# A change to a kernel

A Trainium2 kernel in raw Bass for eight cores. Each change is traced through the code before it is run; then its result is given, and at the end why.

## The inputs

From the reference program:

~~~python
D_MODEL = 1024
BATCH = 32
SEQ = 2048
DEPTH = 1
DEC_BATCH = 32
DEC_SEQ = 16
PAST_LEN = 2048
CHUNK = 64
LRU_WIDTH = D_MODEL // 2
ATTN_WIDTH = D_MODEL - LRU_WIDTH
HEAD_DIM = 64
N_HEADS = ATTN_WIDTH // HEAD_DIM
N_LRU_BLOCKS = 8
LRU_BLOCK = LRU_WIDTH // N_LRU_BLOCKS
CONV_WIDTH = 4
LRU_C = 8.0
LEFT_CHUNKS = 8
BAND = (LEFT_CHUNKS + 1) * CHUNK
MAX_REL = 128
D_FF = ((8 * D_MODEL // 3 + 255) // 256) * 256
IN_COLS = 2 * LRU_WIDTH + 3 * ATTN_WIDTH
EPS = 1e-6
CACHE_ROWS = min(LEFT_CHUNKS * CHUNK, PAST_LEN)
def setup_inputs(seed: int = 0) -> dict:
    key = jax.random.key(seed)
    ks = jax.random.split(key, 24)
    f32 = jnp.float32
    def nrm(k, shape, s):
        return s * jax.random.normal(k, shape, f32)
    u = jax.random.uniform(ks[14], (DEPTH, LRU_WIDTH), f32, 0.9, 0.999)
    s = u ** (1.0 / LRU_C)
    lam = jnp.log(s) - jnp.log1p(-s)
    return {
        'x_prompt': nrm(ks[0], (BATCH, SEQ, D_MODEL), 1.0),
        'x_sample': nrm(ks[1], (DEC_BATCH, DEC_SEQ, D_MODEL), 1.0),
        'state_conv': nrm(ks[2], (DEPTH, DEC_BATCH, CONV_WIDTH - 1, LRU_WIDTH), 1.0),
        'state_lru': nrm(ks[3], (DEPTH, DEC_BATCH, LRU_WIDTH), 0.5),
        'cache_k': nrm(ks[4], (DEPTH, DEC_BATCH, CACHE_ROWS, N_HEADS, HEAD_DIM), 1.0),
        'cache_v': nrm(ks[5], (DEPTH, DEC_BATCH, CACHE_ROWS, N_HEADS, HEAD_DIM), 1.0),
        'norm_mix': 1.0 + nrm(ks[6], (DEPTH, D_MODEL), 0.05),
        'w_in': nrm(ks[7], (DEPTH, D_MODEL, IN_COLS), D_MODEL ** -0.5),
        'conv_w': nrm(ks[8], (DEPTH, CONV_WIDTH, LRU_WIDTH), CONV_WIDTH ** -0.5),
        'conv_b': nrm(ks[9], (DEPTH, LRU_WIDTH), 0.02),
        'lru_wa': nrm(ks[10], (DEPTH, N_LRU_BLOCKS, LRU_BLOCK, LRU_BLOCK), LRU_BLOCK ** -0.5),
        'lru_ba': nrm(ks[11], (DEPTH, LRU_WIDTH), 0.02),
        'lru_wx': nrm(ks[12], (DEPTH, N_LRU_BLOCKS, LRU_BLOCK, LRU_BLOCK), LRU_BLOCK ** -0.5),
        'lru_bx': nrm(ks[13], (DEPTH, LRU_WIDTH), 0.02),
        'lru_lambda': lam,
        'rel_bias': nrm(ks[15], (DEPTH, N_HEADS, 2 * MAX_REL + 1), 0.1),
        'norm_lru_out': 1.0 + nrm(ks[16], (DEPTH, LRU_WIDTH), 0.05),
        'norm_attn_out': 1.0 + nrm(ks[17], (DEPTH, ATTN_WIDTH), 0.05),
        'w_out': nrm(ks[18], (DEPTH, D_MODEL, D_MODEL), D_MODEL ** -0.5),
        'norm_ffn': 1.0 + nrm(ks[19], (DEPTH, D_MODEL), 0.05),
        'w_gate': nrm(ks[20], (DEPTH, D_MODEL, D_FF), D_MODEL ** -0.5),
        'w_up': nrm(ks[21], (DEPTH, D_MODEL, D_FF), D_MODEL ** -0.5),
        'w_down': nrm(ks[22], (DEPTH, D_FF, D_MODEL), D_FF ** -0.5),
        'norm_final': 1.0 + nrm(ks[23], (D_MODEL,), 0.05),
    }
~~~

## The kernel

This version passes the check below. Parts that the changes do not touch are left out, as marked.

~~~python
import numpy as np
from contextlib import ExitStack
import concourse.bass as bass
import concourse.mybir as mybir
from concourse.bass_utils import run_bass_kernel_spmd
F32 = mybir.dt.float32
BF16 = mybir.dt.bfloat16
AF = mybir.ActivationFunctionType
ALU = mybir.AluOpType
D = 1024
LW = 512
DFF = 2816
# ... lines 13 to 16 left out
NCD = dict(allow_slow_non_contiguous=True)
# ... lines 18 to 23 left out
B_GU = list(range(8, 19))
B_DN = list(range(19, 25))
NBLK = 25
NFW = 5
# ... lines 28 to 33 left out
def tiles_of(NSEQ, SEQ, NS, DSEQ):
    NT = SEQ // 512
    tiles = []
# ... lines 37 to 40 left out
    tiles.append(dict(kind="s", s=0, t=0, nb=1, nr=NS * DSEQ, ntok=NS * DSEQ, nseg=NS, L=DSEQ, last=True, row0=0,
                      woff=512, vblk=[4]))
# ... lines 43 to 56 left out
def rounds_of(T, NS):
# ... lines 58 to 61 left out
    for i, (m, hg, kb, fst, lst) in enumerate(us):
        if fst or len(out[-1]) == 3:
            out.append([])
        out[-1].append(i)
    return out + [[]]
def plan_of(T, NS):
    plan = [[] for _ in range(NSLOTS)]
    def put(s, *step):
        plan[s].append(step)
    prompt = T["kind"] == "p"
    for b in range(T["nb"]):
        put(11 + b, "sq1", b)
        put(12 + b, "xs1", b)
        put(14 + b, "t1", b)
    for i, m in enumerate(IN_ORDER[T["kind"]]):
        put(18 + i if prompt else 16 + i + 4 * (i >= 8), "in", m)
    for b in range(T["nb"]):
        put(34 + b if prompt else 24, "v", b)
        if T["last"]:
            put(19 + b if prompt else 24, "k", b)
    if prompt:
        for i in range(len(rounds_of(T, NS))):
            put(34 + i, "att", i)
        for m in range(4):
            put(39 + 4 * m, "sqA", m)
    else:
        for sq in range(NS):
            for half in range(2):
                put(25 + 7 * sq + half, "ckx", sq, half)
                put(26 + 7 * sq + half, "ck", sq, half)
            for i in range(4):
                put((28, 30, 31, 32)[i] + 7 * sq, "att", 4 * sq + i)
            put(29 + 7 * sq, "cv", sq, 0)
            put(30 + 7 * sq, "cv", sq, 1)
        put(54, "att", 4 * NS)
        put(55, "att", 4 * NS + 1)
        put(56, "sqA", 0)
    l = 0 if prompt else 10
    for pr in range(2):
        for q in range(2):
            c = 2 * pr + q
            put(l + (19, 29)[pr] + q, "conv", c)
            put(l + (21, 31)[pr] + q, "ucb", c)
            put(l + (21, 28)[pr] + q, "gelA", c)
            put(l + (23, 30)[pr] + q, "gelB", c)
            put(l + (24, 32)[pr] + q, "ga", c)
            put(l + (26, 34)[pr], "root", c)
# ... lines 109 to 114 stand in the diff
        put(s + 1, "yab", b)
        put(s + 2, "tA", b)
        put(s + 3, "o", b, 0)
        put(s + 4 if prompt else s + 3, "o", b, 1)
        put(s + 5, "sq2", b)
        put(s + 7, "xs2", b)
        put(s + 8, "t2", b)
    return plan
def build(NSEQ, SEQ, NS, DSEQ=16):
# ... lines 124 to 127 left out
    state_conv = dt("state_conv", [NS, 3, LW])
    state_lru = dt("state_lru", [NS, LW])
# ... lines 130 to 149 left out
    O = "ExternalOutput"
    y_prompt = dt("y_prompt", [NSEQ * SEQ, D], O)
    y_sample = dt("y_sample", [NS * DSEQ, D], O)
    prompt_conv = dt("prompt_conv", [NSEQ, 3, LW], O)
    prompt_lru = dt("prompt_lru", [NSEQ, LW], O)
    prompt_k = dt("prompt_k", [NSEQ, 512, 512], O)
    prompt_v = dt("prompt_v", [NSEQ, 512, 512], O)
    sample_conv = dt("sample_conv", [NS, 3, LW], O)
    sample_lru = dt("sample_lru", [NS, LW], O)
# ... lines 159 to 163 left out
    tiles = tiles_of(NSEQ, SEQ, NS, DSEQ)
    J = len(tiles)
    BLK, UN, GRP, KV, LAST = [0], [0], [0], [0], [0]
    for T in tiles:
        BLK.append(BLK[-1] + T["nb"])
        UN.append(UN[-1] + len(units_of(T, NS)))
# ... lines 170 to 175 stand in the diff
    mix = lambda p, s: plans[p][s] if p < J else []
    def chunk(j, s):
        return ("gu"[s % 2], s // 2) if s < 2 * NF else ("d", (s - 2 * NF) // 11, (s - 2 * NF) % 11)
    fturn, mturn, mpos, xturn, fn, mn, mlast = {}, {}, {}, {}, [0] * 4, [0] * 3, 0
# ... lines 180 to 190 left out
    for p in range(J + 2):
        for s in range(NSLOTS):
            now += 1
            if p >= 2 and s < tiles[p - 2]["nb"]:
                xturn["n3", p - 2, s] = len(xturn)
            if p < J and 5 <= s < 5 + tiles[p]["nb"]:
                xload_at[p, s - 5] = now
            if 1 <= p <= J:
                j, ck = p - 1, chunk(p - 1, s)
                if ck[0] in "gu":
                    take_f((ck[0], j, ck[1]), s % 4)
                    if ck[0] == "g":
                        f_loads.append([(j, "gu", ck[1]), ("u", j, ck[1]), now + 1])
                else:
                    if ck[2] == 0:
                        for b in range(tiles[j]["nb"]):
                            take_f(("d", j, ck[1], b), b)
                    if ck[2] % 2 == 0:
                        i = ck[2] // 2
                        f_loads.append([(j, "dn", ck[1], i), 10 * j + 5 * ck[1] + i + 1 if i < 5 else
                                        ("d", j, ck[1], tiles[j]["nb"] - 1), now + (1 if i < 5 else 0)])
            for step in mix(p, s):
                nbank = 3 if tiles[p]["kind"] == "p" else 2
                kind, a = step[0], step[1:]
                if kind in ("t1", "t2", "tA", "in", "v", "k", "ssl", "o", "ck"):
# ... lines 216 to 231 left out
                if kind == "o" and a == (0, 0):
                    for half in range(4):
                        m_loads.append([(p, "out", half), ("o", p, tiles[p]["nb"] - 1, 1)])
# ... lines 235 to 240 left out
    slot0 = xload_at[J - 1, 0] - 5
    order += [(slot0 + 5, -2, 0, ("state",))]
    for sq in range(NS):
        for half in range(2):
            order += [(slot0 + (28 + 7 * (sq - 1) + half if sq else 10), 2, half, ("ck", sq, half)),
                      (slot0 + (31 + 7 * (sq - 1) + half if sq else 10), 3, half, ("cv", sq, half))]
    order = [o[3] for o in sorted(order, key=lambda o: o[:3])]
    with ExitStack() as es:
        sb = lambda n, s, d=F32: es.enter_context(nc.sbuf_tensor(n, s, d))
        sem = lambda n: es.enter_context(nc.semaphore(n))
        fw = sb("fw", [128, NFW, 2048], BF16)
        mw = sb("mw", [128, NMW, 2048], BF16)
        X = sb("X", [128, 2, 4, D])
        actT = sb("actT", [128, 8, 512], BF16)
        ffnT = sb("ffnT", [128, 8, 512], BF16)
        hT = sb("hT", [128, NF, 512], BF16)
        tmp = sb("tmp", [128, 2, 4, 512])
        upre = sb("upre", [128, 4, 515])
        gbuf = sb("gbuf", [128, 4, 512])
        qT = sb("qT", [128, 8, 512], BF16)
        kT = sb("kT", [128, 4, 1024], BF16)
        vext = sb("vext", [128, 8, 8, 66], BF16)
        ucb = sb("ucb", [128, 2, 512], BF16)
        y2 = sb("y2", [128, 2, 512], BF16)
        pT = sb("pT", [128, 4, 512], BF16)
        ya = sb("ya", [128, 4, 512])
        yab = sb("yab", [128, 2, 512], BF16)
        xsb = sb("xsb", [128, 2, D], BF16)
        biasT = sb("biasT", [128, 3, 8, 128], BF16)
        biasN = sb("biasN", [64, 8, 64], BF16)
        scr = sb("scr", [128, 2, 512])
        gfin = sb("gfin", [128, D])
        gw = sb("gw", [128, 2, 4, 128], BF16)
        ident = sb("ident", [128, 128], BF16)
        ones = sb("ones", [128, 2], BF16)
# ... lines 276 to 282 stand in the diff
        psM = [pp("psM%d" % i) for i in range(3)]
        psO = pp("psO")
        CW = lambda j, c: cst[:, j * 4 + c: j * 4 + c + 1]
        CB = lambda c: cst[:, 16 + c: 17 + c]
# ... lines 287 to 294 left out
        with ExitStack() as es1:
# ... lines 296 to 302 left out
            u_misc, u_e0, u_e1, u_e2 = sem("u_misc"), sem("u_e0"), sem("u_e1"), sem("u_e2")
            u_stg, u_wsc = [sem("u_stg0"), sem("u_stg1")], [sem("u_wsc0"), sem("u_wsc1")]
            u_gst, u_mask, u_bn, u_id, u_half, u_lam, u_ext, u_b, u_cvt_act, u_cvt_dve = (
                sem("u_" + n) for n in ("gst", "mask", "bn", "id", "half", "lam", "ext", "b", "cvt_act", "cvt_dve"))
# ... lines 307 to 309 left out
            for blk in range(NBLK):
                n_stg[blk % 2] += 16 * (2 if blk in B_GU else 1)
                stg_at.append(n_stg[blk % 2])
                k = 1 if blk in B_DN else 4 if blk in B_OUT else 8
                parts.append(parts[-1] + k)
                act_at.append(sum(on_act(i) for i in range(parts[-1])))
                dve_at.append(parts[-1] - act_at[-1])
# ... lines 317 to 365 left out
            def _(sp):
                for gi, src in enumerate([norm_mix, norm_ffn]):
                    sp.dma_start(out=gains[:, gi, :], in_=src.rearrange("(k p) -> p k", p=128), **NCD).then_inc(u_misc, 16)
                sp.dma_start(out=gains[:, 2, 0:4], in_=norm_lru_out.rearrange("(k p) -> p k", p=128), **NCD).then_inc(u_misc, 16)
                sp.dma_start(out=gains[:, 2, 4:8], in_=norm_attn_out.rearrange("(k p) -> p k", p=128), **NCD).then_inc(u_misc, 16)
                sp.dma_start(out=cst[:, 0:16].rearrange("p (j c) -> p j c", j=4),
                             in_=conv_w.rearrange("j (c p) -> p j c", p=128), **NCD).then_inc(u_misc, 16)
                for col, src in [(16, conv_b), (20, lru_ba), (24, lru_bx), (36, lru_lambda)]:
                    sp.dma_start(out=cst[:, col:col + 4], in_=src.rearrange("(c p) -> p c", p=128), **NCD).then_inc(u_misc, 16)
                sp.dma_start(out=CBH, in_=bass.AP(tensor=rel_bias.tensor, offset=256, ap=[[0, 128], [257, 8]]),
                             **NCD).then_inc(u_misc, 16)
# ... lines 377 to 380 left out
                for g, src in enumerate([lru_wa, lru_wx]):
                    for n in range(8):
                        jj, hf = n // 2, n % 2
                        sp.dma_start(out=gst[hf * 64:(hf + 1) * 64, g, jj, hf * 64:(hf + 1) * 64],
                                     in_=src[n]).then_inc(u_misc, 16)
# ... lines 386 to 400 left out
                for blk in range(NBLK):
# ... lines 402 to 404 left out
                    for dst, src in sources(blk):
                        sp.dma_start(out=dst, in_=src).then_inc(u_stg[blk % 2], 16)
# ... lines 407 to 410 left out
            def _(g):
                g.memset(gst[:], 0.0).then_inc(u_gst, 1)
                g.memset(cst[:, 40:41], -0.5).then_inc(u_half, 1)
                g.memset(cst[:, 41:42], 0.5).then_inc(u_half, 1)
# ... lines 415 to 417 left out
                                base=0, channel_multiplier=1).then_inc(u_id, 1)
                g.memset(BNf[:], NEG).then_inc(u_bn, 1)
                g.memset(ones[:], 1.0).then_inc(u_half, 1)
                for blk in range(8):
# ... lines 422 to 427 stand in the diff
                g.memset(biasT[0:64, 0, :, 64:128], NEG).then_inc(u_mask, 1)
                g.wait_ge(u_b, 4)
                g.memset(biasT[64:128, 2, :, 0:64], NEG).then_inc(u_mask, 1)
                for blk in range(NBLK):
# ... lines 432 to 479 left out
                            a.activation(out=ov, in_=iv, func=AF.Copy,
                                         scale=1.0 if gain is None else gain).then_inc(u_cvt_act, 1)
        block = es.enter_context(nc.Block())
        s_f = [sem("f%d" % i) for i in range(NFW)]
# ... lines 484 to 492 stand in the diff
        m_filled = [sem("m_filled%d" % i) for i in range(3)]
        m_taken = [sem("m_taken%d" % i) for i in range(3)]
# ... lines 495 to 505 stand in the diff
        bank = lambda key: mturn[key][0]
        fbank = lambda key: fturn[key][0]
        V = lambda T, c, k: tmp[:, c % 2, k - 1, 0:T["ntok"]]
        yv = lambda c: gbuf[:, c, :].bitcast(BF16)[:, 0:512]
        def kvst(T, which, b):
            if which == "k":
                return ya[0:T["nr"], b, :]
            return upre[0:T["nr"], b, 3:515] if T["kind"] == "p" else ya[0:T["nr"], 3, :]
# ... lines 514 to 519 stand in the diff
            e.wait_ge(m_taken[mturn[key][0]], mturn[key][1] + 1)
        def wait_ffilled(e, key):
            e.wait_ge(f_filled[fturn[key][0]], fturn[key][1] + 1)
        def wait_ftaken(e, key):
# ... lines 524 to 533 left out
        def _(pe):
# ... lines 535 to 554 left out
            def feed_forward(j, s):
                T = tiles[j]
                nb, nr, TS, ck = T["nb"], T["nr"], slice(0, T["ntok"]), chunk(j, s)
                if ck[0] in "gu":
                    f = ck[1]
# ... lines 560 to 589 left out
            def project(p, T, m):
                TS = slice(0, T["ntok"])
# ... lines 592 to 612 left out
            def gates(p, T, c):
                TS = slice(0, T["ntok"])
# ... lines 615 to 619 left out
            def squares(p, T, pr):
                nr = T["nr"]
                pe.wait_ge(g_y2, 4 * p + 2 * pr + 2)
# ... lines 623 to 628 left out
            def scores(p, T, u):
                m, hg, kb, _, _ = units[p][u]
# ... lines 631 to 651 left out
            def values(p, T, u):
                m, hg, kb, fst, lst = units[p][u]
                if T["kind"] == "p":
                    nk, w, vb, o = 128, 128, (4 * T["t"] + m - 4 + kb) % 8, psO
                    if fst:
                        wait_taken(pe, ("v", p, m))
                        if GRP[p] + 2 * m + hg:
                            pe.wait_ge(d_fin, GRP[p] + 2 * m + hg)
                else:
                    nk, w, vb, o = 128 if m < NS else 64, 64, kb, (psO, psM[2])[hg]
                    if fst:
                        wait_taken(pe, ("v", p, 0))
                        pe.wait_ge(d_fin, GRP[p])
                        pe.wait_ge(m_taken[2], mn[2])
                    if m < NS:
                        pe.wait_ge(a_cv, 4 * m + kb + 1)
# ... lines 668 to 674 left out
            def attention(p, T, i):
# ... lines 676 to 682 left out
                for u in rounds[p][i]:
                    if T["kind"] == "s" and u % 8 == 0 and u < 8 * NS:
                        for half in range(2):
                            wait_taken(pe, ("ck", p, u // 8, half))
                    scores(p, T, u)
            def y_transposes(p, T, b):
                nr = T["nr"]
                pe.wait_ge(d_yab, BLK[p] + b + 1)
# ... lines 691 to 695 left out
            def out(p, T, b, half):
                nr = T["nr"]
                if b == 0 and half == 0:
                    pe.wait_ge(d_yl, 4 * p + 4)
# ... lines 700 to 711 left out
            for p in range(J + 1):
                for s in range(NSLOTS):
                    if p:
                        feed_forward(p - 1, s)
                    for kind, *a in mix(p, s):
# ... lines 717 to 727 left out
                        elif kind == "ck":
                            transposes(("ck", p, a[0], a[1]), d_ck, 2 * a[0] + a[1] + 1, 128)
# ... lines 730 to 735 left out
                        elif kind == "t2":
                            transposes(("t2", p, a[0]), d_xs2, BLK[p] + a[0] + 1, T["nr"])
        @block.scalar
        def _(a):
            def feed_forward(j, s):
                ck, TS = chunk(j, s), slice(0, tiles[j]["ntok"])
                if ck[0] == "g":
                    f = ck[1]
# ... lines 744 to 748 left out
            def square3(j, b):
                nr, q = tiles[j]["nr"], xturn["n3", j, b] % 2
# ... lines 751 to 753 left out
                a.activation(out=xsb[0:nr, q, :], in_=X[0:nr, j % 2, b, :], func=AF.Square,
                             accum_out=st[0:nr, SS3 + b:SS3 + b + 1]).then_inc(a_sq3, 1)
            def square1(p, T, b):
# ... lines 757 to 759 left out
                a.activation(out=xsb[0:nr, q, :], in_=X[0:nr, p % 2, b, :], func=AF.Square,
                             accum_out=st[0:nr, SS1 + b:SS1 + b + 1]).then_inc(a_sq1, 1)
            def evict(key, dst, n, nr, b):
                if b % 2 == 0:
                    t = bank(key)
                    wait_filled(a, key)
                    a.activation(out=dst[:, :, b * 128:b * 128 + nr], in_=bf8(t)[:, 0:n, 0:nr],
                                 func=AF.Copy).then_inc(m_taken[t], 1)
            def project(p, T, m):
                TS, c, t = slice(0, T["ntok"]), m % 4, bank(("in", p, m))
                wait_filled(a, ("in", p, m))
                if m < 4:
# ... lines 772 to 778 stand in the diff
                elif m < 8:
                    if p:
                        wait_filled(a, ("o", p - 1, tiles[p - 1]["nb"] - 1, 1))
                    a.activation(out=gbuf[:, c, TS], in_=psM[t][:, TS], func=AF.Copy).then_inc(m_taken[t], 1)
# ... lines 783 to 789 left out
            def rows(p, T, which, b):
                nr, t = T["nr"], bank((which, p, b))
                wait_filled(a, (which, p, b))
                if which == "v":
                    i = a.activation(out=vext[0:nr, T["vblk"][b], :, 0:64],
                                     in_=psM[t][0:nr, :].rearrange("p (h d) -> p h d", h=8), func=AF.Copy)
                    if not T["last"]:
                        i.then_inc(m_taken[t], 1)
                if T["last"]:
# ... lines 799 to 806 stand in the diff
                a.wait_ge(d_cv, 16 * p + 4 * c + 4)
                if c >= 2:
                    wait_filled(a, ("ga", p, c - 2, 1))
                a.activation(out=ucb[:, c % 2, TS], in_=V(T, c, 4), func=AF.Copy).then_inc(a_ucb, 1)
            def gelu_square(p, T, c):
                TS = slice(0, T["ntok"])
                wait_taken(a, ("in", p, 4 + c))
                if 4 * p + c - 1 > 0:
                    a.wait_ge(d_b, 4 * p + c - 1)
                a.activation(out=V(T, c, 1), in_=gbuf[:, c, TS], func=AF.Square).then_inc(a_gsq, 1)
            def gelu_tanh(p, T, c):
                a.wait_ge(g_g2, 4 * p + c + 1)
                a.activation(out=V(T, c, 1), in_=V(T, c, 1), func=AF.Tanh).then_inc(a_tg, 1)
            def gates(p, T, c):
                TS = slice(0, T["ntok"])
                tr, ti = bank(("ga", p, c, 0)), bank(("ga", p, c, 1))
                wait_filled(a, ("ga", p, c, 0))
                a.wait_ge(d_gl, 4 * p + c + 1)
# ... lines 825 to 827 left out
                if 4 * p + c - 1 > 0:
                    a.wait_ge(d_scan, 4 * p + c - 1)
# ... lines 830 to 838 left out
            def cached_keys(p, sq, half):
                t = bank(("ck", p, sq, half))
                wait_filled(a, ("ck", p, sq, half))
# ... lines 842 to 851 left out
            def exponentials(p, T, u):
# ... lines 853 to 858 left out
                else:
                    sv = psM[t][:].rearrange("p (j q) -> p j q", j=4)
                    pv = pT[:, U % 4, 0:256].rearrange("p (j q) -> p j q", j=4)
                    if m < NS:
                        a.wait_ge(g_z, u + 1)
# ... lines 864 to 869 left out
            def square_y(p, T, b):
                nr = T["nr"]
                a.wait_ge(d_fin, GRP[p] + 2 * b + 2)
                if BLK[p] + b >= 1:
                    a.wait_ge(a_sqA, BLK[p] + b)
                a.activation(out=yab[0:nr, b % 2, :], in_=ya[0:nr, b, :], func=AF.Square,
                             accum_out=st[0:nr, SSA + b:SSA + b + 1]).then_inc(a_sqA, 1)
            def square2(p, T, b):
# ... lines 878 to 881 left out
                a.activation(out=xsb[0:nr, q, :], in_=X[0:nr, p % 2, b, :], func=AF.Square,
                             accum_out=st[0:nr, SS2 + b:SS2 + b + 1]).then_inc(a_sq2, 1)
# ... lines 884 to 927 left out
        def _(v):
            def feed_forward(j, s):
                T, ck, TS = tiles[j], chunk(j, s), slice(0, tiles[j]["ntok"])
                nb, nr = T["nb"], T["nr"]
                if ck[0] == "u":
                    f = ck[1]
                    tg, tu, s0 = fbank(("g", j, f)), fbank(("u", j, f)), scr[:, f % 2, TS]
                    v.wait_ge(a_tanh, NF * j + f + 1)
                    v.scalar_tensor_tensor(out=s0, in0=s0, scalar=1.0, in1=psF[tg][:, TS], op0=ALU.add,
# ... lines 937 to 939 left out
                    v.scalar_tensor_tensor(out=hT[:, f, TS], in0=s0, scalar=0.5, in1=psF[tu][:, TS], op0=ALU.mult,
                                           op1=ALU.mult).then_inc(f_taken[tu], 1)
                elif ck[0] == "d" and ck[2] == 10:
                    half = ck[1]
# ... lines 944 to 948 left out
            def final(j, b):
                nr = tiles[j]["nr"]
                v.wait_ge(g_r3, BLK[j] + b + 1)
                v.scalar_tensor_tensor(out=X[0:nr, j % 2, b, :], in0=X[0:nr, j % 2, b, :], scalar=st[0:nr, R3 + b:R3 + b + 1],
                                       in1=gfin[0:nr, :], op0=ALU.mult, op1=ALU.mult).then_inc(d_y, 1)
            def scale(key, rcol, ready, at, done, par, nr, b):
                v.wait_ge(ready, at)
                v.tensor_scalar(out=xsb[0:nr, xturn[key] % 2, :], in0=X[0:nr, par, b, :],
                                scalar1=st[0:nr, rcol + b:rcol + b + 1], scalar2=None, op0=ALU.mult).then_inc(done, 1)
            def evict(key, dst, n, nr, b):
                if b % 2:
                    t = bank(key)
                    wait_filled(v, key)
                    v.tensor_copy(out=dst[:, :, b * 128:b * 128 + nr], in_=bf8(t)[:, 0:n, 0:nr]).then_inc(m_taken[t], 1)
            def conv(p, T, c):
                L = T["L"]
# ... lines 965 to 971 stand in the diff
                n = 16 * p + 4 * c
                v.tensor_scalar(out=V4, in0=uv(T, c)[:, :, 3:3 + L], scalar1=CW(3, c), scalar2=CB(c), op0=ALU.mult,
                                op1=ALU.add).then_inc(d_cv, 1)
                for i, k in enumerate((2, 1, 0)):
                    v.wait_ge(d_cv, n + i + 1)
                    v.scalar_tensor_tensor(out=V4, in0=uv(T, c)[:, :, k:k + L], scalar=CW(k, c), in1=V4, op0=ALU.mult,
                                           op1=ALU.add).then_inc(d_cv, 1)
            def gelu(p, T, c):
                TS = slice(0, T["ntok"])
                v.wait_ge(a_tg, 4 * p + c + 1)
                v.scalar_tensor_tensor(out=gbuf[:, c, TS], in0=V(T, c, 1), scalar=1.0, in1=gbuf[:, c, TS], op0=ALU.add,
                                       op1=ALU.mult).then_inc(d_gl, 1)
            def gate(p, T, c):
                wait_taken(v, ("ga", p, c, 1))
                v.wait_ge(d_cv, 16 * p + 4 * c + 4)
                v.scalar_tensor_tensor(out=V(T, c, 2), in0=V(T, c, 2), scalar=1.0, in1=V(T, c, 4), op0=ALU.add,
                                       op1=ALU.mult).then_inc(d_iu, 1)
            def scan(p, T, c):
                TS = slice(0, T["ntok"])
                V1, V2, V3, V4 = (V(T, c, k) for k in (1, 2, 3, 4))
                v.wait_ge(a_sqrt, 4 * p + c + 1)
                v.wait_ge(d_iu, 4 * p + c + 1)
                v.tensor_tensor(out=V2, in0=V2, in1=V1, op=ALU.mult).then_inc(d_b, 1)
                v.wait_ge(d_b, 4 * p + c + 1)
                if p:
                    v.wait_ge(g_hp, 4 * (p - 1) + c + 1)
                for sg in range(T["nseg"]):
                    i = v.tensor_tensor_scan(out=seg(T, V4)[:, sg, :], data0=seg(T, V3)[:, sg, :],
                                             data1=seg(T, V2)[:, sg, :], initial=hprev[:, c, sg:sg + 1], op0=ALU.mult,
                                             op1=ALU.add)
                i.then_inc(d_scan, 1)
# ... lines 1003 to 1008 stand in the diff
                if pr == 0:
                    v.tensor_scalar(out=st[0:nr, SL0:SL0 + nb], in0=psM[t][0:nr, 0:nb], scalar1=1.0 / LW, scalar2=EPS,
                                    op0=ALU.mult, op1=ALU.add).then_inc(m_taken[t], 1)
                else:
                    wait_taken(v, ("ssl", p, 0))
                    v.scalar_tensor_tensor(out=st[0:nr, TLC:TLC + nb], in0=psM[t][0:nr, 0:nb], scalar=1.0 / LW,
                                           in1=st[0:nr, SL0:SL0 + nb], op0=ALU.mult, op1=ALU.add).then_inc(m_taken[t], 1)
            def finish(p, T, u):
                m, hg, kb, _, lst = units[p][u]
# ... lines 1018 to 1022 left out
                r = st[0:nq, RS + hg * 4:RS + hg * 4 + 4]
                v.wait_ge(p_pv, UN[p] + u + 1)
                v.reciprocal(out=r, in_=ov[:, :, 64]).then_inc(d_rc, 1)
                v.wait_ge(d_rc, g + 1)
                if T["last"]:
                    v.wait_ge(s_k, 16 * KV[p + 1])
                v.tensor_tensor(out=ya[0:nq, b, hg * 256:(hg + 1) * 256].rearrange("p (h d) -> p h d", h=4),
                                in0=ov[:, :, 0:64], in1=r.unsqueeze(2).to_broadcast([nq, 4, 64]),
                                op=ALU.mult).then_inc(d_fin, 1)
            def scale_y(p, T, b):
                nr = T["nr"]
                v.wait_ge(g_sca, BLK[p] + b + 1)
                if b >= 2:
                    wait_filled(v, ("tA", p, b - 2))
                v.tensor_scalar(out=yab[0:nr, b % 2, :], in0=ya[0:nr, b, :], scalar1=st[0:nr, SCA + b:SCA + b + 1],
                                scalar2=None, op0=ALU.mult).then_inc(d_yab, 1)
            def residual(p, T, b, half):
# ... lines 1040 to 1042 left out
                v.scalar_tensor_tensor(out=xh, in0=psM[t][0:nr, :], scalar=st[0:nr, RL + b:RL + b + 1], in1=xh,
                                       op0=ALU.mult, op1=ALU.add).then_inc(m_taken[t], 1)
            def cached_keys(p, sq, half):
                q = xturn["ck", p, sq, half] % 2
                v.wait_ge(s_ck[half], 16 * (sq + 1))
                wait_xsb(v, ("ck", p, sq, half))
                v.tensor_copy(out=xsb[:, q, :].rearrange("p (cb f) -> p cb f", cb=2), in_=cstK(half)).then_inc(d_ck, 1)
            for p in range(J + 2):
                for s in range(NSLOTS):
                    if 1 <= p <= J:
                        feed_forward(p - 1, s)
                    if p >= 2 and 1 <= s <= tiles[p - 2]["nb"]:
                        final(p - 2, s - 1)
                    for kind, *x in mix(p, s):
                        T = tiles[p]
                        if kind == "xs1":
                            scale(("t1", p, x[0]), R1, g_r1, BLK[p] + x[0] + 1, d_xs1, p % 2, T["nr"], x[0])
                        elif kind == "t1":
                            evict(("t1", p, x[0]), actT, 8, T["nr"], x[0])
                        elif kind == "conv":
                            conv(p, T, x[0])
                        elif kind == "gelB":
                            gelu(p, T, x[0])
                        elif kind == "ga":
                            gate(p, T, x[0])
                        elif kind == "scan":
# ... lines 1069 to 1074 stand in the diff
                            for u in rounds[p][x[0] - 1]:
                                finish(p, T, u)
                        elif kind == "yab":
                            scale_y(p, T, x[0])
# ... lines 1079 to 1082 left out
                        elif kind == "xs2":
                            scale(("t2", p, x[0]), R2, g_r2, BLK[p] + x[0] + 1, d_xs2, p % 2, T["nr"], x[0])
# ... lines 1085 to 1087 left out
        def _(g):
            def rsqrt(nr, ss, tc, rc, ready, at, mid, done):
                g.wait_ge(ready, at)
                g.tensor_scalar(out=st[0:nr, tc:tc + 1], in0=st[0:nr, ss:ss + 1], scalar1=1.0 / D, scalar2=EPS, op0=ALU.mult,
                                op1=ALU.add).then_inc(mid, 1)
                g.wait_ge(mid, at)
                g.tensor_tensor(out=st[0:nr, rc:rc + 1], in0=st[0:nr, tc:tc + 1], in1=EM05[0:nr, :], op=ALU.pow).then_inc(done, 1)
            def store(j, b):
                T = tiles[j]
                nr, r0 = T["nr"], T["row0"] + b * 128
                g.wait_ge(d_y, BLK[j] + b + 1)
                g.dma_start(out=(y_prompt if T["kind"] == "p" else y_sample)[r0:r0 + nr, :],
                            in_=X[0:nr, j % 2, b, :]).then_inc(s_y[b], 16)
# ... lines 1101 to 1112 stand in the diff
                        g.memset(upre[:, c, 0:3], 0.0).then_inc(g_hist, 1)
                    else:
                        g.tensor_copy(out=upre[:, c, 0:3], in_=upre[:, c, 512:515]).then_inc(g_hist, 1)
            def rows(p, T, which, b):
                if T["last"]:
                    wait_taken(g, (which, p, b))
                    if T["kind"] == "p":
                        dst = (prompt_v if which == "v" else prompt_k)[T["s"]][b * 128:(b + 1) * 128, :]
                    else:
                        dst = (sample_v if which == "v" else sample_k)[:, :]
                    g.dma_start(out=dst, in_=kvst(T, which, b)).then_inc(s_k if which == "k" else s_v, 16)
            def gelu_poly(p, T, c):
                V1 = V(T, c, 1)
                g.wait_ge(a_gsq, 4 * p + c + 1)
                g.tensor_scalar(out=V1, in0=V1, scalar1=C1, scalar2=C0, op0=ALU.mult, op1=ALU.add).then_inc(g_g1, 1)
                g.wait_ge(g_g1, 4 * p + c + 1)
                g.tensor_tensor(out=V1, in0=V1, in1=gbuf[:, c, 0:T["ntok"]], op=ALU.mult).then_inc(g_g2, 1)
            def after_scan(p, T, c):
                TS, nseg, L = slice(0, T["ntok"]), T["nseg"], T["L"]
# ... lines 1132 to 1145 stand in the diff
                g.wait_ge(d_yl, 4 * p + c + 1)
                if c >= 2:
                    wait_filled(g, ("ssl", p, 0))
                elif p:
                    wait_filled(g, ("ssl", p - 1, 1))
                g.tensor_tensor(out=y2[:, c % 2, TS], in0=yv(c)[:, TS], in1=yv(c)[:, TS], op=ALU.mult).then_inc(g_y2, 1)
            def lru_scale(p, T):
                nb, nr = T["nb"], T["nr"]
                wait_taken(g, ("ssl", p, 1))
                g.tensor_tensor(out=st[0:nr, RL:RL + nb], in0=st[0:nr, TLC:TLC + nb],
                                in1=EM05[0:nr, :].to_broadcast([nr, nb]), op=ALU.pow).then_inc(g_rl, 1)
                g.tensor_tensor(out=st[0:nr, SQL:SQL + nb], in0=st[0:nr, TLC:TLC + nb],
                                in1=EP05[0:nr, :].to_broadcast([nr, nb]), op=ALU.pow).then_inc(g_sql, 1)
            def attention_scale(p, T, b):
                nr, n = T["nr"], BLK[p] + b + 1
                g.wait_ge(a_sqA, n)
                g.tensor_scalar(out=st[0:nr, TAC + b:TAC + b + 1], in0=st[0:nr, SSA + b:SSA + b + 1], scalar1=1.0 / LW,
                                scalar2=EPS, op0=ALU.mult, op1=ALU.add).then_inc(g_ta, 1)
                g.wait_ge(g_ta, n)
                g.tensor_tensor(out=st[0:nr, SCA + b:SCA + b + 1], in0=st[0:nr, TAC + b:TAC + b + 1], in1=EM05[0:nr, :],
                                op=ALU.pow).then_inc(g_sa, 1)
                g.wait_ge(g_sa, n)
# ... lines 1168 to 1173 stand in the diff
                g.memset(pT[:, U % 4, 0:256], 0.0).then_inc(g_z, 1)
            for p in range(J + 2):
                for s in range(NSLOTS):
                    if p >= 2 and s < tiles[p - 2]["nb"]:
                        n = BLK[p - 2] + s + 1
                        rsqrt(tiles[p - 2]["nr"], SS3 + s, T3C + s, R3 + s, a_sq3, n, g_t3, g_r3)
                    if p >= 2 and 1 <= s <= tiles[p - 2]["nb"]:
                        store(p - 2, s - 1)
                    for kind, *x in mix(p, s):
                        T = tiles[p]
                        if kind == "sq1":
                            rsqrt(T["nr"], SS1 + x[0], T1C + x[0], R1 + x[0], a_sq1, BLK[p] + x[0] + 1, g_t1, g_r1)
                        elif kind == "conv":
# ... lines 1187 to 1191 left out
                        elif kind == "scan":
                            after_scan(p, T, x[0])
                        elif kind == "rl":
                            lru_scale(p, T)
                        elif kind == "att" and T["kind"] == "s":
# ... lines 1197 to 1211 stand in the diff
        def _(sp):
            for what, *x in order:
                if what == "f":
                    (j, kind, *at), _, _ = f_loads[x[0]]
                    if x[0] >= NFW:
                        last = f_loads[x[0] - NFW][1]
                        if isinstance(last, int):
                            sp.wait_ge(p_dn, last)
                        else:
                            wait_ffilled(sp, last)
                    if kind == "gu":
                        f = at[0]
                        src = wsc[B_GU[f // 2]][:, (f % 2) * 2048:(f % 2 + 1) * 2048]
                    else:
                        half, i = at
                        w = 2048 if i < 5 else 1024
                        src = wsc[B_DN[i]][:, half * w:(half + 1) * w]
                    w = src.shape[1]
                    sp.dma_start(out=fw[:, x[0] % NFW, 0:w], in_=src).then_inc(s_f[x[0] % NFW], 16)
                elif what == "m":
# ... lines 1232 to 1235 left out
                    src = wsc[blk][:, (i % 2) * 2048:(i % 2 + 1) * 2048]
                    sp.dma_start(out=mw[:, x[0] % NMW, :], in_=src).then_inc(s_m[x[0] % NMW], 16)
                elif what == "x":
                    p, b = x
                    T = tiles[p]
                    if p >= 2:
                        sp.wait_ge(s_y[b], 16 * (p - 1))
                    r0 = T["row0"] + b * 128
# ... lines 1244 to 1260 stand in the diff
                        sp.wait_ge(d_ck, 2 * (sq - 1) + half + 1)
                    elif J >= 3:
                        sp.wait_ge(s_y[1 + half], 16 * (J - 2))
                    sp.dma_start(out=cstK(half), in_=cache_k[sq][half * 256:(half + 1) * 256, :].rearrange("(c p) f -> p c f", p=128)
                                 ).then_inc(s_ck[half], 16)
                elif what == "cv":
# ... lines 1267 to 1269 left out
                    elif half == 0 and J >= 3:
                        sp.wait_ge(s_y[3], 16 * (J - 2))
                    elif half == 1:
                        sp.wait_ge(d_yab, BLK[J - 1])
# ... lines 1274 to 1277 left out
def kernel(**inputs):
    NC = 8
    B, SEQ, _ = inputs["x_prompt"].shape
    DB, DSEQ, _ = inputs["x_sample"].shape
    NSEQ = B // NC
    NS = DB // NC
# ... lines 1284 to 1294 left out
    for c in range(NC):
# ... lines 1296 to 1298 left out
        m["state_conv"] = f(inputs["state_conv"][0, c * NS:(c + 1) * NS])
        m["state_lru"] = f(inputs["state_lru"][0, c * NS:(c + 1) * NS])
        m["cache_k"] = f(inputs["cache_k"][0, c * NS:(c + 1) * NS]).reshape(NS, 512, 512)
        m["cache_v"] = f(inputs["cache_v"][0, c * NS:(c + 1) * NS]).reshape(NS, 512, 512)
        in_maps.append(m)
# ... lines 1304 to 1317 left out
~~~

## The check

Each version is built for the chip and then run in the instruction-level simulator with its race detector on. The run must end, and the outputs must be finite and agree with the reference within bounds. A version can fail by a data race, a semaphore race, a deadlock, NaN or inf, wrong values, a read of memory that it has not written, or a refusal by the build. The simulator fills memory that was never written with NaN and refuses most reads of bytes that still belong to an earlier tile.

## Change 1, to the kernel above

~~~diff
--- before.py
+++ after.py
@@ -109,6 +109,9 @@
             put(l + (27, 35)[pr] + q, "scan", c)
         put(l + (31, 39)[pr], "ssl", pr)
     put(l + 39, "rl")
+    put(l + 38, "tail")
+    if not prompt:
+        put(18, "state")
     for b in range(T["nb"]):
         s = 39 + 4 * b if prompt else 56
         put(s, "sca", b)
@@ -170,6 +173,7 @@
         GRP.append(GRP[-1] + (8 if T["kind"] == "p" else 2))
         KV.append(KV[-1] + (T["nb"] if T["last"] else 0))
         LAST.append(LAST[-1] + T["last"])
+    GW = [8 * sum(T["last"] * T["nseg"] for T in tiles[:j]) for j in range(J + 1)]
     units = [units_of(T, NS) for T in tiles]
     rounds = [rounds_of(T, NS) for T in tiles]
     plans = [plan_of(T, NS) for T in tiles]
@@ -276,7 +280,8 @@
         cst = sb("cst", [128, 64])
         st = sb("st", [128, 96])
         hprev = sb("hprev", [128, 4, 4])
-        hlast = sb("hlast", [128, 4, 4])
+        tails = sb("tails", [128, 2, 32])
+        rowsT = sb("rowsT", [128, 2, 32])
         gains = sb("gains", [128, 3, 8])
         pp = lambda n: es.enter_context(nc.psum_tensor(n, [128, 512], F32))
         psF = [pp("psF%d" % i) for i in range(4)]
@@ -422,6 +427,8 @@
                     g.memset(vext[:, blk, :, 64:65], 1.0).then_inc(u_half, 1)
                 g.memset(qT[:], 0.0).then_inc(u_half, 1)
                 g.memset(hprev[:], 0.0).then_inc(u_half, 1)
+                g.memset(tails[:], 0.0).then_inc(u_half, 1)
+                g.memset(rowsT[:], 0.0).then_inc(u_half, 1)
                 g.memset(upre[:], 0.0).then_inc(u_half, 1)
                 g.memset(biasT[:, 0, :, :], 0.0).then_inc(u_mask, 1)
                 g.wait_ge(u_mask, 1)
@@ -484,9 +491,7 @@
         s_m = [sem("m%d" % i) for i in range(NMW)]
         s_x = [sem("x%d" % b) for b in range(4)]
         s_y = [sem("y%d" % b) for b in range(4)]
-        s_conv = [sem("conv%d" % c) for c in range(4)]
-        s_lru = [sem("lru%d" % c) for c in range(4)]
-        s_k, s_v, s_state = sem("k"), sem("v"), sem("state")
+        s_k, s_v, s_state, s_tail = sem("k"), sem("v"), sem("state"), sem("tail")
         s_ck, s_cv = [sem("ck%d" % h) for h in range(2)], [sem("cv%d" % h) for h in range(2)]
         f_filled = [sem("f_filled%d" % i) for i in range(4)]
         f_taken = [sem("f_taken%d" % i) for i in range(4)]
@@ -495,11 +500,11 @@
         p_pv, p_dn = sem("p_pv"), sem("p_dn")
         a_sq1, a_ucb, a_gsq, a_e1, a_e2, a_tg, a_sqrt, a_sqA, a_sq2, a_tanh, a_sq3, a_cv = (
             sem("a_" + n) for n in ("sq1", "ucb", "gsq", "e1", "e2", "tg", "sqrt", "sqA", "sq2", "tanh", "sq3", "cv"))
-        d_xs1, d_cv, d_iu, d_gl, d_b, d_scan, d_yl, d_rc, d_fin, d_ssl, d_yab, d_xs2, d_y, d_ck = (
-            sem("d_" + n) for n in ("xs1", "conv", "iu", "gl", "b", "scan", "yl", "rc", "fin", "ssl", "yab", "xs2", "y", "ck"))
-        g_t1, g_r1, g_hist, g_g1, g_g2, g_hp, g_y2, g_rl, g_sql, g_ta, g_sa, g_sca, g_t2, g_r2, g_t3, g_r3, g_z, g_hl = (
+        d_xs1, d_cv, d_iu, d_gl, d_b, d_scan, d_yl, d_rc, d_fin, d_ssl, d_yab, d_xs2, d_y, d_ck, d_tail, d_st = (
+            sem("d_" + n) for n in ("xs1", "conv", "iu", "gl", "b", "scan", "yl", "rc", "fin", "ssl", "yab", "xs2", "y", "ck", "tail", "st"))
+        g_t1, g_r1, g_hist, g_g1, g_g2, g_hp, g_y2, g_rl, g_sql, g_ta, g_sa, g_sca, g_t2, g_r2, g_t3, g_r3, g_z, g_w, g_si = (
             sem("g_" + n) for n in ("t1", "r1", "hist", "g1", "g2", "hp", "y2", "rl", "sql", "ta", "sa", "sca", "t2",
-                                    "r2", "t3", "r3", "z", "hl"))
+                                    "r2", "t3", "r3", "z", "w", "si"))
         uv = lambda T, c: upre[:, c, 0:T["nseg"] * (3 + T["L"])].rearrange("p (s l) -> p s l", s=T["nseg"])
         seg = lambda T, V: V.rearrange("p (s l) -> p s l", s=T["nseg"])
         bf8 = lambda bank: psM[bank][:].bitcast(BF16).rearrange("p (k c) -> p k c", k=8)
@@ -514,6 +519,18 @@
         xpar = (J - 1) % 2
         cstK = lambda half: X[:, xpar, 1 + half, :].rearrange("p (c f) -> p c f", c=2)
         cstV = lambda half: X[:, xpar, 3, :].rearrange("p (c f) -> p c f", c=2) if half == 0 else ya[:, 1:3, :]
+        CV = lambda sg: 12 * (sg % 2)
+        HV = lambda sg: 24 + 4 * (sg % 2)
+        def tail_views(conv, lru, nseg):
+            out = []
+            for kb in range((nseg + 1) // 2):
+                n = min(2, nseg - 2 * kb)
+                cr = conv[2 * kb:2 * kb + n].rearrange("s j (c p) -> (s j c) p", p=128)
+                hr = lru[2 * kb:2 * kb + n].rearrange("s (c p) -> (s c) p", p=128)
+                for g in range(4):
+                    out.append((cr[:, 32 * g:32 * g + 32], rowsT[32 * g:32 * g + 12 * n, kb, :]))
+                    out.append((hr[:, 32 * g:32 * g + 32], rowsT[32 * g + 24:32 * g + 24 + 4 * n, kb, :]))
+            return out
         def wait_filled(e, key):
             e.wait_ge(m_filled[mturn[key][0]], mturn[key][1] + 1)
         def wait_taken(e, key):
@@ -772,7 +789,6 @@
                     if p:
                         a.wait_ge(g_hist, 4 * (p - 1) + c + 1)
                     if LAST[p]:
-                        a.wait_ge(s_conv[c], 16 * LAST[p])
                         a.wait_ge(s_v, 16 * KV[p])
                     a.activation(out=uv(T, c)[:, :, 3:3 + T["L"]], in_=seg(T, psM[t][:, TS]),
                                  func=AF.Copy).then_inc(m_taken[t], 1)
@@ -799,8 +815,7 @@
                     if which == "k" or T["kind"] == "s":
                         a.wait_ge(d_yab, BLK[p])
                     else:
-                        a.wait_ge(d_cv, 16 * p + 16)
-                        a.wait_ge(s_conv[b], 16 * (LAST[p] + T["nseg"]))
+                        a.wait_ge(g_hist, 4 * p + 4)
                     a.activation(out=kvst(T, which, b), in_=psM[t][0:nr, :], func=AF.Copy).then_inc(m_taken[t], 1)
             def conv_copy(p, T, c):
                 TS = slice(0, T["ntok"])
@@ -965,7 +980,7 @@
                 V4 = seg(T, V(T, c, 4))
                 wait_taken(v, ("in", p, c))
                 if T["kind"] == "s":
-                    v.wait_ge(s_state, 16 * (4 * NS + 4))
+                    v.wait_ge(g_si, 3 * ((NS + 1) // 2) + 1)
                 if 4 * p + c - 1 > 0:
                     v.wait_ge(d_yl, 4 * p + c - 1)
                     v.wait_ge(g_hp, 4 * p + c - 1)
@@ -1003,6 +1018,14 @@
                 v.wait_ge(d_scan, 4 * p + c + 1)
                 v.scalar_tensor_tensor(out=yv(c)[:, TS], in0=gbuf[:, c, TS], scalar=0.5, in1=V4, op0=ALU.mult,
                                        op1=ALU.mult).then_inc(d_yl, 1)
+            def tail(p, T):
+                v.wait_ge(g_w, GW[p + 1])
+                if LAST[p]:
+                    v.wait_ge(s_tail, 16 * 8 * LAST[p])
+                v.transpose(out=rowsT[:], in_=tails[:]).then_inc(d_tail, 1)
+            def state():
+                v.wait_ge(s_state, 16 * 8 * ((NS + 1) // 2))
+                v.transpose(out=tails[:], in_=rowsT[:]).then_inc(d_st, 1)
             def sum_squares(p, T, pr):
                 nb, nr, t = T["nb"], T["nr"], bank(("ssl", p, pr))
                 wait_filled(v, ("ssl", p, pr))
@@ -1069,6 +1092,10 @@
                             scan(p, T, x[0])
                         elif kind == "ssl":
                             sum_squares(p, T, x[0])
+                        elif kind == "tail" and T["last"]:
+                            tail(p, T)
+                        elif kind == "state":
+                            state()
                         elif kind == "ckx":
                             cached_keys(p, x[0], x[1])
                         elif kind == "att" and x[0]:
@@ -1101,12 +1128,13 @@
             def history(p, T, c):
                 if T["last"]:
                     wait_taken(g, ("in", p, c))
+                    if c == 0 and LAST[p]:
+                        g.wait_ge(d_tail, LAST[p])
                     if T["kind"] == "s":
-                        g.wait_ge(s_state, 16 * (4 * NS + 4))
+                        g.wait_ge(g_si, 3 * ((NS + 1) // 2) + 1)
                     for sg in range(T["nseg"]):
-                        dst = (prompt_conv[T["s"]] if T["kind"] == "p" else sample_conv[sg])[:, c * 128:(c + 1) * 128]
-                        g.dma_start(out=dst.rearrange("j p -> p j"), in_=uv(T, c)[:, sg, T["L"]:T["L"] + 3],
-                                    **NCD).then_inc(s_conv[c], 16)
+                        g.tensor_copy(out=tails[:, sg // 2, CV(sg):CV(sg) + 12].rearrange("p (j c) -> p j c", c=4)[:, :, c],
+                                      in_=uv(T, c)[:, sg, T["L"]:T["L"] + 3]).then_inc(g_w, 1)
                 if T["kind"] == "p":
                     g.wait_ge(d_cv, 16 * p + 4 * c + 4)
                     if T["last"]:
@@ -1132,14 +1160,9 @@
                 V4 = V(T, c, 4)
                 g.wait_ge(d_scan, 4 * p + c + 1)
                 if T["last"]:
-                    if LAST[p]:
-                        g.wait_ge(s_lru[c], 16 * LAST[p])
-                    g.tensor_copy(out=hlast[:, c, 0:nseg], in_=seg(T, V4)[:, :, L - 1]).then_inc(g_hl, 1)
-                    g.wait_ge(g_hl, 4 * LAST[p] + c + 1)
                     for sg in range(nseg):
-                        dst = (prompt_lru[T["s"]] if T["kind"] == "p" else sample_lru[sg])[c * 128:(c + 1) * 128]
-                        g.dma_start(out=dst.rearrange("(p o) -> p o", o=1), in_=hlast[:, c, sg:sg + 1],
-                                    **NCD).then_inc(s_lru[c], 16)
+                        g.tensor_copy(out=tails[:, sg // 2, HV(sg) + c:HV(sg) + c + 1],
+                                      in_=seg(T, V4)[:, sg, L - 1:L]).then_inc(g_w, 1)
                     g.memset(hprev[:, c, 0:1], 0.0).then_inc(g_hp, 1)
                 else:
                     g.tensor_copy(out=hprev[:, c, 0:1], in_=V4[:, T["ntok"] - 1:T["ntok"]]).then_inc(g_hp, 1)
@@ -1168,6 +1191,26 @@
                 g.wait_ge(g_sql, p + 1)
                 g.tensor_tensor(out=st[0:nr, SCA + b:SCA + b + 1], in0=st[0:nr, SCA + b:SCA + b + 1],
                                 in1=st[0:nr, SQL + b:SQL + b + 1], op=ALU.mult).then_inc(g_sca, 1)
+            def tail(p, T):
+                g.wait_ge(d_tail, LAST[p] + 1)
+                conv, lru = (prompt_conv, prompt_lru) if T["kind"] == "p" else (sample_conv, sample_lru)
+                s0 = T["s"] if T["kind"] == "p" else 0
+                for dst, src in tail_views(conv[s0:s0 + T["nseg"]], lru[s0:s0 + T["nseg"]], T["nseg"]):
+                    g.dma_start(out=dst, in_=src).then_inc(s_tail, 16)
+            def state(p):
+                g.wait_ge(d_st, 1)
+                g.wait_ge(g_hist, 4 * p)
+                g.wait_ge(g_hp, 4 * p)
+                g.wait_ge(s_v, 16 * KV[p])
+                g.memset(upre[:, :, 0:NS * 19], 0.0).then_inc(g_si, 1)
+                g.wait_ge(g_si, 1)
+                for kb in range((NS + 1) // 2):
+                    for s2 in range(2):
+                        sg = 2 * kb + s2
+                        g.tensor_copy(out=upre[:, :, sg * 19:sg * 19 + 3],
+                                      in_=tails[:, kb, CV(sg):CV(sg) + 12].rearrange("p (j c) -> p c j", c=4)).then_inc(g_si, 1)
+                    g.tensor_copy(out=hprev[:, :, 2 * kb:2 * kb + 2],
+                                  in_=tails[:, kb, 24:32].rearrange("p (s c) -> p c s", s=2)).then_inc(g_si, 1)
             def clear(p, u):
                 U = UN[p] + u
                 g.wait_ge(p_pv, U - 3)
@@ -1197,15 +1240,17 @@
                             for u in rounds[p][x[0]]:
                                 if units[p][u][0] < NS:
                                     clear(p, u)
+                        elif kind == "tail" and T["last"]:
+                            tail(p, T)
+                        elif kind == "state":
+                            state(p)
                         elif kind == "sca":
                             attention_scale(p, T, x[0])
                         elif kind == "sq2":
                             rsqrt(T["nr"], SS2 + x[0], T2C + x[0], R2 + x[0], a_sq2, BLK[p] + x[0] + 1, g_t2, g_r2)
-            n_p = LAST[J - 1]
             for b in range(4):
                 g.wait_ge(s_y[b], 16 * (J if b == 0 else J - 1))
-                g.wait_ge(s_conv[b], 16 * (n_p + NS))
-                g.wait_ge(s_lru[b], 16 * (n_p + NS))
+            g.wait_ge(s_tail, 16 * 8 * (LAST[J - 1] + (NS + 1) // 2))
             g.wait_ge(s_k, 16 * KV[J])
             g.wait_ge(s_v, 16 * KV[J])
         @block.sync
@@ -1244,17 +1289,10 @@
                     sp.dma_start(out=X[0:T["nr"], p % 2, b, :], in_=(xp if T["kind"] == "p" else xs)[r0:r0 + T["nr"], :]
                                  ).then_inc(s_x[b], 16)
                 elif what == "state":
-                    sp.wait_ge(s_v, 16 * KV[J - 1])
-                    for c in range(4):
-                        sp.wait_ge(g_hist, 4 * (J - 1))
-                        sp.wait_ge(s_conv[c], 16 * LAST[J - 1])
-                        sp.wait_ge(g_hp, 4 * (J - 1))
-                        for sg in range(NS):
-                            sp.dma_start(out=upre[:, c, sg * 19:sg * 19 + 3],
-                                         in_=state_conv[sg][:, c * 128:(c + 1) * 128].rearrange("j p -> p j"),
-                                         **NCD).then_inc(s_state, 16)
-                        sp.dma_start(out=hprev[:, c, 0:NS], in_=state_lru[:, c * 128:(c + 1) * 128].rearrange("s p -> p s"),
-                                     **NCD).then_inc(s_state, 16)
+                    sp.wait_ge(s_tail, 16 * 8 * LAST[J - 1])
+                    sp.wait_ge(d_tail, LAST[J - 1])
+                    for src, dst in tail_views(state_conv, state_lru, NS):
+                        sp.dma_start(out=dst, in_=src).then_inc(s_state, 16)
                 elif what == "ck":
                     sq, half = x
                     if sq:
~~~

### Trace

1. Hunks in order.
- Plan: step "tail" at slot l+38 on every tile, and "state" at slot 18 on the sample tile.
- GW: cumulative 8·last·nseg.
- SBUF: `hlast` (64 B) goes; `tails` and `rowsT` [128,2,32] F32 (256 B each) come.
- Setup: two GpSimd memsets with `u_half`.
- Semaphores: s_conv[4], s_lru[4], g_hl go; s_tail, d_tail, d_st, g_w, g_si come.
- Helpers: CV, HV, tail_views.
- ACT project: the s_conv wait goes. ACT rows: d_cv and s_conv become g_hist.
- DVE conv: s_state becomes g_si. DVE gains `tail` and `state` transposes.
- GpSimd history and after_scan: DMAs become copies into `tails`. GpSimd gains `tail` and `state`.
- End waits: s_tail. SP "state": 16 row DMAs into rowsT.

2. Sizes. NSEQ=4, SEQ=2048, NS=4, so J=17; tiles 0 to 15 are prompt, tile 16 is sample. LAST[16]=4. SBUF grows by 448 B per partition; NMW is not printed, so no total is formed.

3. Is the layout right? Column of `tails` for segment sg is 12·(sg%2)+4j+c for conv and 24+4·(sg%2)+c for the LRU state. In a 32×32 block transpose, partition 32g+q column i goes to partition 32g+i column q. The DRAM rows "(s j c)" have row 12s+4j+c with step 128, and `cr[:, 32 * g:32 * g + 32]` picks positions 32g.. of p. These agree. The last piece, sg=3: kb=1, columns 12..23 and 28..31, also agrees. The Trainium skill states that DVE transposes 32×32 blocks independently; it does not say whether a 4-byte dtype in this 3-D form is accepted. The printed lines neither confirm nor refuse it.

4. Are the counts right? A prompt tail gives 4·2=8 DMAs, a sample tail 16. `s_tail, 16 * 8 * (LAST[J - 1] + (NS + 1) // 2)` is 128·6=768 = 4·128+256. State: 16 DMAs give 256, and DVE waits 256. g_w: a prompt last tile gives 4 conv + 4 LRU = 8; sample 16+16=32=8·4. g_si: 1 + 2·(2+1) = 7, and `3 * ((NS + 1) // 2) + 1` is 7. All counts match.

5. Is reuse of rowsT ordered? DVE waits `s_tail, 16 * 8 * LAST[p]` before each transpose, so earlier stores have read rowsT. SP waits s_tail 512 and d_tail 4 before loading state. DVE then waits s_state 256 before reading. For n=2 the loads cover rows 0..23 and 24..31 of each group, so all of rowsT holds state. That closes it.

6. Is reuse of `tails` ordered? Writers: history at c==0 waits `d_tail, LAST[p]`, later chunks follow on the same engine. The DVE tail waits GW[p+1]: 8 for tile 3, 64 for the sample. The state transpose overwrites tails after s_state, which follows SP's d_tail wait. The sample's history waits g_si 7, hence after the reads by `state(p)`. Ordered.

7. Can it hang? SP's state entry at slot 5 of tile 16 needs tile 15's tail at slot 38. Before, it needed g_hp 64 from that same tile's scans, a similar depth. DVE state at slot 18 precedes conv at slot 29, and GpSimd state waits only on d_st, on old values (g_hist 64, g_hp 64, s_v) and on `g_si, 1` of its own memset. The new lines show no cycle.

8. Removed waits. ACT project dropped s_conv, which guarded upre's last columns from DMA reads. Now GpSimd copies read them, and project of the next tile waits `g_hist, 4 * (p - 1) + c + 1`, issued on GpSimd after that copy. ACT rows "v" waits g_hist 4p+4; each history waits d_cv 16p+4c+4 first, so the DVE readers are covered too. The Trainium skill calls the GpSimd queue strict FIFO, each core taking its own partitions in turn, so copy and later memset keep order per partition.

9. The new memset. GpSimd state has `g.memset(upre[:, :, 0:NS * 19], 0.0).then_inc(g_si, 1)`, covering columns 0..75 of all four chunks. The old state DMAs wrote only `sg * 19:sg * 19 + 3`. Who else writes 0..75 for tile 16? ACT project: `a.activation(out=uv(T, c)[:, :, 3:3 + T["L"]], ...)`, which is columns 3..18, 22..37, 41..56, 60..75. The two overlap in 64 columns per chunk.

10. What orders that activation against the memset? Before it ACT waits, for p=16: the filled bank, `g_hist, 4 * (p - 1) + c + 1` = 61..64, and `s_v, 16 * KV[p]`. All of those come from tile 15 or from PE. The memset's own waits are d_st 1, g_hist 64, g_hp 64 and the same s_v. None involves ("in",16,c). g_si is awaited only by DVE conv, GpSimd history and GpSimd itself. So no direct edge runs either way.

11. Is there an indirect edge? The activation would have to follow something GpSimd completes after slot 18. IN_ORDER for the sample is not printed; "in" runs at slots 16..23 and from 28, and conv of chunk 0 is at 29, so u0 is at 28 or earlier. GpSimd work between slots 18 and 28: the k and v stores of slot 24, signalling s_k and s_v up to KV[17], and the clears g_z of att 0 at slot 28. ACT's s_v wait uses KV[16], so it does not need the new store. DVE's s_k wait at KV[p+1] sits in finish, from slot 30 on. g_z is waited in exponentials; "in" is put into slot 28 before "att", so ACT reaches u0 first. x1's rsqrt (slot 11) and the n3 rsqrt and stores (slots 0..4) precede the state step.

12. Could PE's bank turn carry the order? PE waits on m_taken, taken by ACT or DVE. DVE has run its state transpose by then, but that is before the memset, not after it. A new edge from g_si to PE would be a changed line, and none is in the diff. The PE project lines 592 to 612 are left out, but they are unchanged and can name only old semaphores; the printed GpSimd increments in this window are the ones listed in step 11.

13. Consequence. If the memset lands late, u0 becomes zero and conv, LRU and sample_conv are wrong. With the slots as planned the memset probably runs early, since the state rows arrive about ten slots ahead of u0, so values may come out right. The order is timing alone, and a detector sees a write-write conflict on upre between GpSimd and ACT.

14. Remaining places. The hprev copies wait g_hp 64 and are read by scan after conv's g_si wait. The added memsets on u_half come after the ones already printed.

15. Weighing. Counts, layout and the tails/rowsT hand-offs hold. The fault is the unordered overlap between `g.memset(upre[:, :, 0:NS * 19], 0.0)` and ACT's eviction of u on the sample tile, present on every schedule as a missing edge. Zeroed values are the second possibility, a refusal of the transpose the third. The expected first failure is a data race on upre.

Verdict before the run: it fails with a data race (chance of passing: 10 in 100).

### Result

The version failed with a data race.

~~~text
RaceCondition: Single-core race (core 0)
WRITE(upre) without proper synchronization with prior op WRITE(upre) which is Pool instruction #1131, but this WRITE is only synchronized with Pool instructions through #1130.
Prior Instruction I-37868 :  PL Memset out=[dt.float32@upre_set:[[2060, 128], [515, 4], [1, 76]]] mode=Const constant=0  update:S[g_si]++1
Current Instruction I-29876 : ACT Activation out=[dt.float32@upre_set+3:[[2060, 128], [19, 4], [1, 16]]] in=[dt.float32@psM0_set:[[512, 128], [1, 64]], 0, 1, 0] func=ActivationFunctionType.Copy  update:S[m_taken0]++1
~~~

## Trying a fix

Steps 9 to 11 found this fault. Pool #1131, the memset of 76 columns in four chunks of `upre` that raises `g_si`, meets ACT's write from `upre_set+3`, four runs of 16, ordered only through Pool #1130. ACT's sample-tile eviction must wait for `g_si`; the full count 7 also covers the state copies.

~~~diff
--- before.py
+++ after.py
@@ -791,4 +791,6 @@
                     if LAST[p]:
                         a.wait_ge(s_v, 16 * KV[p])
+                    if T["kind"] == "s":
+                        a.wait_ge(g_si, 3 * ((NS + 1) // 2) + 1)
                     a.activation(out=uv(T, c)[:, :, 3:3 + T["L"]], in_=seg(T, psM[t][:, TS]),
                                  func=AF.Copy).then_inc(m_taken[t], 1)
~~~

The wait puts all seven state writes before each sample eviction into `upre`, so neither zeroes nor history columns can cross it. The new risk is a deadlock if u0 came before slot 18, where DVE and GpSimd do their state steps. The conv and gelA slots make u0 at slot 28 likely. A fault in the transposes or `tails` may still show behind the first one, though the counts and hand-offs agree. Chance of passing: 85 in 100.

The patched version passed the check.

The run confirms that waiting on `g_si` removes the reported race and that no deadlock follows; slot 28 for u0 stays likely, since `IN_ORDER` is not printed. The patch cures the fault with more order than it needs: count 1 would cover the memset, and the other six stand for copies to bytes that ACT does not write here. The smaller count was not run, nor the patched version on a chip.

## Why change 1 failed

Two engines that write the same bytes need an order by semaphores between the two writes, direct or through other engines. Before the change no such order was needed: the state DMAs wrote only `sg * 19:sg * 19 + 3` of each chunk, and ACT wrote only the 16 columns behind those.

On a chip the engines run unsynchronized, so a late memset could zero u before conv reads it: the missing order is real. Program order makes the memset likely to run first; how often it would lose is not run.

The trace in hindsight. The forecast was right. Steps 9 and 10 decided it. One side remark is false: step 14 puts the added u_half memsets after the ones already there, but in the diff they stand before `g.memset(upre[:], 0.0).then_inc(u_half, 1)`. The race does not turn on it. Steps 11 and 12 rest partly on left-out lines: IN_ORDER and PE's `project` are not printed. The message settles that no indirect edge reached ACT. Step 3's doubt about the transpose in 3-D form is settled for the checker only: the patched version keeps both `v.transpose` lines. Step 13's wrong values were not seen in the first run, which stopped at the race. The step 4 count of 7 holds for the failing version and for the patched one.

To carry over. When a DMA into narrow columns is replaced by an engine-side clear plus copies, compare the clear's whole range with every engine's, the clearing engine's own included, and every DMA's reads and writes of that buffer. Check that semaphores, directly or through other engines, or for the clearing engine's own accesses a wait or an explicit drain, order each overlapping access before or after the clear, as the data requires.
